# A change to a kernel

A Trainium2 kernel in Tile. Each change is traced through the code before it is run; then its result is given, and at the end why.

## The inputs

From the reference program:

~~~python
D_MODEL = 1024
BATCH = 1
SEQ = 256
DEPTH = 1
CHUNK = 64
D_RNN = 1024
RNN_BLOCKS = 16
RNN_BLOCK_DIM = D_RNN // RNN_BLOCKS
CONV_WIDTH = 4
LRU_C = 8.0
N_HEADS = 16
N_KV_HEADS = 4
HEAD_DIM = 64
D_ATTN = N_HEADS * HEAD_DIM
D_KV = N_KV_HEADS * HEAD_DIM
IDX_HEADS = 8
IDX_DIM = 64
TOPK_MAX = 256
D_FF = 4 * D_MODEL
N_BRANCHES = 2
EPS = 1e-6
SPLITS = (D_RNN, D_RNN, D_ATTN, D_KV, D_KV, IDX_HEADS * IDX_DIM, IDX_DIM, IDX_HEADS, N_BRANCHES * D_MODEL)
D_IN = D_RNN + D_RNN + D_ATTN + D_KV + D_KV + IDX_HEADS * IDX_DIM + IDX_DIM + IDX_HEADS + N_BRANCHES * D_MODEL
ATTN_HEADS = 4
QK_DIM = 64
V_DIM = 2 * QK_DIM
ATTN_WIDTH = ATTN_HEADS * V_DIM
ROPE_DIM = QK_DIM // 4
ROPE_THETA = 500000.0
Q_BLOCK = 128
HYENA_WIDTH = D_MODEL // 2
HYENA_ORDER = 2
FILTER_BANDS = 16
FILTER_EMB = 2 * FILTER_BANDS + 1
FILTER_HIDDEN = 64
DECAY_TARGET = 1e-2
FAST_DECAY_PCT = 0.3
SLOW_DECAY_PCT = 1.5
Q_COLS = ATTN_HEADS * 2 * QK_DIM
K_COLS = ATTN_HEADS * 2 * QK_DIM
def setup_inputs(seed=0):
    out = dict(first_inputs(seed))
    for name, value in second_inputs(seed + 1).items():
        if name != "x":
            out[name + "_2"] = value
    return out
def setup_inputs(seed=0):
    import zlib
    import numpy as np
    out = dict(_drawn_inputs(seed))
    spreads = {}
    factors = {'norm1_w': 2.788,
     'rg_ba': 8.0,
     'rg_bx': 8.0,
     'q_norm_w': 8.0,
     'k_norm_w': 8.0,
     'idx_k_norm_w': 3.891,
     'gate_b': 8.0,
     'norm2_w': 2.713,
     'norm1_g_2': 6.416,
     'short_conv_b_2': 8.0,
     'q_norm_g_2': 35.842,
     'k_norm_g_2': 42.098,
     'lambda_q1_2': 64.0,
     'lambda_k1_2': 32.542,
     'lambda_q2_2': 6.429,
     'lambda_k2_2': 200.0,
     'subln_g_2': 58.568,
     'filt_w1_2': 3.664,
     'filt_b1_2': 8.0,
     'filt_w2_2': 3.409,
     'filt_b2_2': 8.0,
     'filt_w3_2': 3.402,
     'filt_b3_2': 8.0,
     'filt_w_out_2': 3.257,
     'filt_freq_2': 8.0,
     'norm2_g_2': 23.841}
    for name, (base, spread) in spreads.items():
        noise = np.random.default_rng([zlib.crc32(name.encode()), seed]).standard_normal(out[name].shape)
        drawn = base * np.exp(spread * noise) if base else spread * noise
        out[name] = __import__('jax').numpy.asarray(drawn.astype(out[name].dtype))
    for name, factor in factors.items():
        out[name] = (out[name] * factor).astype(out[name].dtype)
    return out
~~~

## The kernel

This version passes the check below.

~~~python
import math
from contextlib import ExitStack
import numpy as np
import concourse.bacc as _bacc
import concourse.bass as bass
import concourse.bass_utils as _bass_utils
import concourse.tile as _tile
from concourse import mybir
F32 = mybir.dt.float32
F32R = mybir.dt.float32r
U32 = mybir.dt.uint32
AF = mybir.ActivationFunctionType
OP = mybir.AluOpType
AX = mybir.AxisListType
P = 128
T = 256
D = 1024
EPS = 1e-6
NEG = -3.0e38
PICKED = -3.4e38
BIG = 1e30
NS = 11
NR = 5
TWO_PI = 2.0 * math.pi
CW1 = 6.28125
CW2 = 0.0019350051879882812
CW3 = TWO_PI - CW1 - CW2
MAGIC = 12582912.0
PI_LO = 3.1415925
GELU_C = math.sqrt(2.0 / math.pi)
def shape_constants():
    f32 = np.float32
    pos = np.arange(T)
    inv = (f32(500000.0) ** (-np.arange(0, 16, 2, dtype=f32) / f32(16))).astype(f32)
    ang = (pos.astype(f32)[:, None] * inv[None, :]).astype(f32)
    cos, sin = np.cos(ang).astype(f32), np.sin(ang).astype(f32)
    small = np.zeros((P, 452), f32)
    small[:, 0:128] = np.eye(P)
    cs = np.concatenate([cos, cos], 1)
    sn = np.concatenate([-sin, sin], 1)
    for t in range(2):
        small[:, 128 + 16 * t:144 + 16 * t] = cs[t * P:(t + 1) * P]
        small[:, 160 + 16 * t:176 + 16 * t] = sn[t * P:(t + 1) * P]
        small[:, 192 + t] = np.arange(P) + t * P
    small[:, 196:452] = np.arange(T)[None, :]
    k = np.arange(256)
    th = 2.0 * np.pi * ((pos[:, None] * k[None, :]) % 512) / 512.0
    fm = np.concatenate([np.cos(th), -np.sin(th)], 1)
    alt = np.where(pos % 2 == 0, 1.0, -1.0)
    fm[:, 256] = alt
    g = np.zeros((512, 256))
    g[0:256] = 2.0 * np.cos(th).T
    g[256:512] = -2.0 * np.sin(th).T
    g[0] = 1.0
    g[256] = alt
    g /= 512.0
    fg = np.zeros((P, 2048), f32)
    fg[:, 0:1024] = fm.reshape(2, P, 512).transpose(1, 0, 2).reshape(P, 1024)
    fg[:, 1024:2048] = g.reshape(4, P, 256).transpose(1, 0, 2).reshape(P, 1024)
    tt = (pos.astype(f32) / f32(255)).astype(f32)
    deltas = np.abs(np.linspace(math.log(1e-2) / 1.5, math.log(1e-2) / 0.3, 512)).astype(f32)
    dec = np.exp(-tt[:, None] * deltas[None, :]).astype(f32)
    dec = dec.reshape(2, P, 512).transpose(1, 0, 2).reshape(P, 1024).copy()
    bands = np.linspace(1e-4, 15, 16).astype(f32)
    a2 = ((f32(2.0 * math.pi / T) * pos.astype(f32))[:, None] * bands[None, :]).astype(f32)
    emb = np.concatenate([tt[:, None], np.cos(a2).astype(f32), -np.sin(a2).astype(f32)], 1)
    delta = np.zeros((16, 16, 32), f32)
    for e in range(16):
        delta[e, e] = 1.0
    return {
        "c_small": small,
        "c_fg": fg,
        "c_decay": dec.astype(f32),
        "c_emb": np.ascontiguousarray(emb.T.astype(f32)),
        "c_delta": delta.reshape(16, 512),
    }
def lay_out(a):
    rows = []
    for nm in ("norm1_w", "conv_w", "conv_b", "rg_ba", "rg_bx", "rg_lambda", "gate_b", "norm2_w", "norm1_g_2",
               "short_conv_w_2", "short_conv_b_2", "hyena_skip_2", "norm2_g_2", "subln_g_2"):
        rows.append(a[nm].reshape(-1, P))
    for nm in ("q_norm_w", "k_norm_w", "idx_k_norm_w", "filt_freq_2", "filt_b1_2", "filt_b2_2", "filt_b3_2"):
        rows.append(np.concatenate([a[nm].reshape(1, 64)] * 2, 1))
    blocks = np.zeros((2, 64, 2, 8, 2, 64), np.float32)
    for g, nm in enumerate(("rg_wa", "rg_wx")):
        w = a[nm].reshape(8, 2, 64, 64)
        for h in range(2):
            blocks[h, :, g, :, h, :] = w[:, h].transpose(1, 0, 2)
    return {
        "vectors": np.ascontiguousarray(np.concatenate(rows, 0).T),
        "rows": np.concatenate([a[nm].reshape(1, 64) for nm in (
            "q_norm_g_2", "k_norm_g_2", "lambda_q1_2", "lambda_k1_2", "lambda_q2_2", "lambda_k2_2")], 0),
        "gate_blocks": blocks.reshape(P, 2048),
    }
_PACKED = ("norm1_w", "conv_w", "conv_b", "rg_ba", "rg_bx", "rg_lambda", "gate_b", "norm2_w", "norm1_g_2",
           "short_conv_w_2", "short_conv_b_2", "hyena_skip_2", "norm2_g_2", "subln_g_2", "q_norm_w", "k_norm_w",
           "idx_k_norm_w", "filt_freq_2", "filt_b1_2", "filt_b2_2", "filt_b3_2", "q_norm_g_2", "k_norm_g_2",
           "lambda_q1_2", "lambda_k1_2", "lambda_q2_2", "lambda_k2_2", "rg_wa", "rg_wx")
def host_arrays(inputs):
    a = {k: np.asarray(v) for k, v in inputs.items()}
    out = {k: v for k, v in a.items() if k not in _PACKED}
    out.update(lay_out(a))
    out.update(shape_constants())
    return out
def build(tc, I, out, dbg=None):
    nc = tc.nc
    ve, ac, te, po, sy = nc.vector, nc.scalar, nc.tensor, nc.gpsimd, nc.sync
    es = ExitStack()
    cst = es.enter_context(tc.tile_pool(name="cst", bufs=1))
    sb = es.enter_context(tc.tile_pool(name="sb", bufs=1))
    psum = es.enter_context(tc.tile_pool(name="ps", bufs=1, space=bass.MemoryType.PSUM))
    dump = dbg if dbg is not None else (lambda *a: None)
    mark = (lambda n: None) if dbg is None else dbg.mark
    def slot(name, dt=F32):
        return sb.tile([P, 2048], dt, name=name, tag="S", bufs=NS)
    def bank(tag="mm"):
        return psum.tile([P, 512], F32, name="bk_" + tag, tag=tag, bufs={"mm": 3, "ac": 5}[tag])
    def col(n, name, bufs=4):
        return sb.tile([P, n], F32, name=name, tag="col%d" % n, bufs=bufs)
    def v3(ap, n):
        return ap.rearrange("p (a b) -> p a b", b=n)
    def bc(ap, axis, n):
        return ap.unsqueeze(axis).to_broadcast([*ap.shape[:axis], n, *ap.shape[axis:]])
    def f(ap):
        return ap.bitcast(F32)
    def mm(o, l, r, start=True, stop=True):
        te.matmul(o, l, r, start=start, stop=stop)
    x_t = slot("x_t")
    xv = x_t.rearrange("p (t d) -> p t d", t=2)
    for t in range(2):
        sy.dma_start(xv[:, t, :], I["x"][0, t * P:(t + 1) * P, :])
    cs = cst.tile([P, 452], F32, name="cs")
    ac.dma_start(cs, I["c_small"])
    idt = cs[:, 0:128]
    vec = cst.tile([P, 176], F32, name="vec")
    ac.dma_start(vec, I["vectors"])
    c1, c2 = vec[:, 0:96], vec[:, 96:176]
    bcr = cst.tile([P, 6, 64], F32, name="bcr")
    po.dma_start(bcr, bass.AP(tensor=I["rows"].tensor, offset=I["rows"].offset, ap=[[0, P], [64, 6], [1, 64]]))
    pieces = []
    def add_fm(key, w, c0, n=2, nk=8):
        for i in range(n):
            pieces.append(((key, i), w[:, c0 + 256 * i:c0 + 256 * (i + 1)].rearrange("(k p) n -> p k n", p=P)))
    def add_tm(key, w, c0, nk=8):
        for h in range(nk // 4):
            pieces.append(((key, h), w[512 * h:512 * (h + 1), c0:c0 + 512].rearrange("(k p) n -> p k n", p=P)))
    w_in, w_in2 = I["w_in"][0], I["w_in_2"][0]
    add_tm("kv", w_in, 3072)
    pieces.append((("ikw", 0), w_in[:, 4096:4168].rearrange("(k p) n -> p k n", p=P)))
    add_fm("iq", w_in, 3584)
    add_tm("q0", w_in, 2048)
    add_tm("q1", w_in, 2560)
    for i in range(4):
        add_fm("rx%d" % i, w_in, 256 * i, 1)
        add_fm("rg%d" % i, w_in, 1024 + 256 * i, 1)
    add_fm("g0", w_in, 4168, 4)
    add_fm("g1", w_in, 5192, 4)
    add_fm("wor", I["w_o_rnn"][0], 0, 4)
    add_fm("woa", I["w_o_attn"][0], 0, 4)
    add_tm("wo0", I["w_out"][0], 0)
    add_tm("wo1", I["w_out"][0], 512)
    wfi, wfo = I["w_ff_in"][0], I["w_ff_out"][0]
    def add_fo(i):
        pieces.append((("fo", i), wfo[256 * i:256 * (i + 1), :].rearrange("(k p) n -> p k n", p=P)))
    for i in range(16):
        pieces.append((("fi", i), wfi[:, 256 * i:256 * (i + 1)].rearrange("(k p) n -> p k n", p=P)))
        if i:
            add_fo(i - 1)
    add_fo(15)
    add_tm("q2", w_in2, 0)
    add_tm("k2", w_in2, 512)
    add_tm("v2", w_in2, 1024)
    add_fm("hz", w_in2, 1536)
    add_fm("h1", w_in2, 2048)
    add_fm("h2", w_in2, 2560)
    add_fm("ga", w_in2, 3072, 4)
    add_fm("gh", w_in2, 4096, 4)
    for key, nm in (("wba", "w_branch_attn_2"), ("wbh", "w_branch_hyena_2")):
        for i in range(2):
            pieces.append(((key, i), I[nm][0][:, 512 * i:512 * (i + 1)].rearrange("(k p) n -> p k n", p=P)))
    add_tm("w20", I["w_out_2"][0], 0)
    add_tm("w21", I["w_out_2"][0], 512)
    for e in range(16):
        for key, nm in (("eg", "w_gate_2"), ("eu", "w_up_2"), ("ed", "w_down_2")):
            for i in range(4):
                pieces.append(((key, e, i), I[nm][0, e, 256 * i:256 * (i + 1), :]
                               .rearrange("(k p) n -> p k n", p=P)))
    index = {k: i for i, (k, _) in enumerate(pieces)}
    first_expert = index["eg", 0, 0]
    n_s = NS - 3
    ring = ["S"] * (n_s - 1) + ["R"] * NR + ["S"]
    cycle = ["wh", "wl", "wh", "wl"] + ["S"] * n_s + ["R"] * NR
    while len(ring) < len(pieces) - first_expert:
        ring += cycle
    loaded = {}
    state = {"next": 0}
    def preload(last):
        while state["next"] <= min(last, len(pieces) - 1):
            i = state["next"]
            k, src = pieces[i]
            tag = "R" if i < first_expert else ring[i - first_expert]
            t = sb.tile([P, 2048], F32, name="w_%d" % i, tag=tag, bufs={"S": NS, "R": NR, "wh": 2, "wl": 2}[tag])
            n = src.shape[1] * src.shape[2]
            tv = t[:, 0:n].rearrange("p (k n) -> p k n", n=src.shape[2])
            sy.dma_start(tv, src)
            loaded[k] = tv
            state["next"] += 1
    def piece(key):
        i = index[key]
        preload(min(i + NR - 1, first_expert - 1) if i < first_expert else i + len(cycle) - 1)
        return loaded.pop(key)
    def split(key):
        raw = piece(key)
        k, n = raw.shape[1], raw.shape[2]
        th = sb.tile([P, 2048], F32R, name="wh", tag="wh", bufs=2)
        tl = sb.tile([P, 2048], F32R, name="wl", tag="wl", bufs=2)
        h = th[:, 0:k * n].rearrange("p (k n) -> p k n", n=n)
        l = tl[:, 0:k * n].rearrange("p (k n) -> p k n", n=n)
        with tc.high_priority():
            ac.copy(h, raw)
            ve.tensor_tensor(l, raw, f(h), OP.subtract)
        return h, l
    def fm(key, x, ps=None, nblk=2):
        h, l = split(key)
        xh, xl = x
        nk = h.shape[1]
        res = []
        for b0 in range(0, h.shape[2] // P, 2):
            ps = bank()
            for b in range(2):
                o = ps[:, b * T:(b + 1) * T]
                cc = slice((b0 + b) * P, (b0 + b + 1) * P)
                for k in range(nk):
                    mm(o, h[:, k, cc], xh[:, k, :], k == 0, False)
                    mm(o, h[:, k, cc], xl[:, k, :], False, False)
                    mm(o, l[:, k, cc], xh[:, k, :], False, k == nk - 1)
            res.append(ps)
        return res
    def tm(key, x, tag="mm"):
        xh, xl = x
        pst = [bank(tag), bank(tag)]
        for half in range(2):
            h, l = split((key, half))
            for k in range(4):
                kk = 4 * half + k
                for t in range(2):
                    ts = slice(t * P, (t + 1) * P)
                    mm(pst[t], xh[:, kk, ts], h[:, k, :], kk == 0, False)
                    mm(pst[t], xh[:, kk, ts], l[:, k, :], False, False)
                    mm(pst[t], xl[:, kk, ts], h[:, k, :], False, kk == 7)
        return pst
    def pair(name):
        th, tl = slot(name + "h", F32R), slot(name + "l", F32R)
        return v3(th, T), v3(tl, T)
    zero = cst.tile([P, 1], F32, name="zero")
    ve.memset(zero, 0.0)
    mhalf = cst.tile([P, 8], F32, name="mhalf")
    ve.memset(mhalf, -0.5)
    ebase = cst.tile([P, 8], F32, name="ebase")
    ve.memset(ebase, math.e)
    def rsqrt_mean(ss, n, cnt):
        ms = col(n, "ms")
        ve.tensor_scalar(ms, ss, 1.0 / cnt, EPS, OP.mult, OP.add)
        rs = col(n, "rs")
        po.tensor_tensor(rs, ms, mhalf[:, 0:n], OP.pow)
        return rs
    def norm_t(xt, w, name):
        xs = slot(name + "s")
        xsv = xs.rearrange("p (t d) -> p t d", t=2)
        ss = col(2, "ss")
        for t in range(2):
            ac.activation(xsv[:, t, :], xt[:, t, :], AF.Square, accum_out=ss[:, t:t + 1])
        rs = rsqrt_mean(ss, 2, D)
        ac.activation(xsv[:, 0, :], xt[:, 0, :], AF.Copy, scale=rs[:, 0:1])
        ve.tensor_scalar(xsv[:, 1, :], xt[:, 1, :], rs[:, 1:2], None, OP.mult)
        h, l = pair(name)
        for j in range(4):
            ps = bank("ac")
            for b in range(2):
                for t in range(2):
                    k = 2 * j + b
                    te.transpose(ps[:, b * T + t * P:b * T + (t + 1) * P], xsv[:, t, k * P:(k + 1) * P], idt)
            for b in range(2):
                k = 2 * j + b
                pb = ps[:, b * T:(b + 1) * T]
                ac.activation(h[:, k, :], pb, AF.Copy, scale=w[:, k:k + 1])
                ve.scalar_tensor_tensor(l[:, k, :], pb, w[:, k:k + 1], f(h[:, k, :]), OP.mult, OP.subtract)
        return h, l
    mark("norm1")
    u = norm_t(xv, c1[:, 0:8], "u")
    mark("kv+idx proj")
    ph1 = ExitStack()
    p1 = ph1.enter_context(tc.tile_pool(name="p1", bufs=1))
    def a2(name):
        return p1.tile([P, 512], F32, name=name, tag="a2", bufs=6)
    def rt(name, dt=F32):
        return p1.tile([P, 512], dt, name=name, tag="r2", bufs=12)
    wab = slot("wab")
    wabv = wab.rearrange("p (g k n) -> p g k n", g=2, k=8)
    po.dma_start(wab, I["gate_blocks"])
    negqk = cst.tile([P, 1], F32, name="negqk")
    ve.tensor_tensor(negqk, c2[:, 73:74], c2[:, 74:75], OP.mult)
    ve.tensor_scalar(negqk, negqk, -0.125, None, OP.mult)
    kvt = slot("kvt")
    kdup = kvt[:, 0:1024].rearrange("p (g t) -> p g t", g=4)
    v_tok = kvt[:, 1024:1536].rearrange("p (t d) -> p t d", t=2)
    ikdup = kvt[:, 1536:1792]
    pst = tm("kv", u)
    for t in range(2):
        ts = slice(t * P, (t + 1) * P)
        ac.copy(v_tok[:, t, :], pst[t][:, 256:512])
        kd = a2("kd")
        ac.activation(kd[:, 0:256], pst[t][:, 0:256], AF.Square)
        ss = col(4, "ssk")
        ve.tensor_reduce(ss, v3(kd[:, 0:256], 64), AX.X, OP.add)
        rs = rsqrt_mean(ss, 4, 64)
        kn = a2("kn")
        ve.tensor_tensor(kn.rearrange("p (g r d) -> p g r d", g=4, r=2), bc(v3(pst[t][:, 0:256], 64), 2, 2),
                         bc(bc(rs, 2, 2), 3, 64), OP.mult)
        ps = bank("ac")
        for g in range(4):
            te.transpose(ps[:, g * P:(g + 1) * P], kn[:, g * P:(g + 1) * P], idt)
        ac.activation(kdup[:, :, ts], v3(ps, P), AF.Copy, scale=negqk[:, 0:1])
    h, l = split(("ikw", 0))
    ps = bank()
    iws = cst.tile([P, 2, 8], F32, name="iws")
    for t in range(2):
        ts = slice(t * P, (t + 1) * P)
        for k in range(8):
            o = ps[:, t * 72:(t + 1) * 72]
            mm(o, u[0][:, k, ts], h[:, k, :], k == 0, False)
            mm(o, u[0][:, k, ts], l[:, k, :], False, False)
            mm(o, u[1][:, k, ts], h[:, k, :], False, k == 7)
    ve.tensor_scalar(iws, v3(ps[:, 0:144], 72)[:, :, 64:72], 64 ** -0.5 * 8 ** -0.5, None, OP.mult)
    sq = a2("sqi")
    ac.activation(v3(sq[:, 0:128], 64), v3(ps[:, 0:144], 72)[:, :, 0:64], AF.Square)
    ss = col(2, "ssi")
    ve.tensor_reduce(ss, v3(sq[:, 0:128], 64), AX.X, OP.add)
    rs = rsqrt_mean(ss, 2, 64)
    ikn = a2("ikn")
    iknv = ikn[:, 0:256].rearrange("p (t r d) -> p t r d", t=2, r=2)
    ve.tensor_tensor(iknv, bc(v3(ps[:, 0:144], 72)[:, :, 0:64], 2, 2), bc(bc(rs, 2, 2), 3, 64), OP.mult)
    ps = bank("ac")
    for t in range(2):
        te.transpose(ps[:, t * P:(t + 1) * P], ikn[:, t * P:(t + 1) * P], idt)
    ac.activation(ikdup, ps[:, 0:256], AF.Copy, scale=c2[:, 75:76])
    iqt = slot("iqt")
    iqv = v3(iqt[:, 0:1024], T)
    for i in range(2):
        ps, = fm(("iq", i), u)
        ac.copy(iqt[:, i * 512:(i + 1) * 512], ps)
    mark("idx")
    spans = ((0, 128), (128, 384))
    sc = p1.tile([P, 384], F32, name="sc", tag="sc", bufs=1)
    mb = p1.tile([P, 384], F32, name="mb", tag="mb", bufs=1)
    ve.memset(sc, 0.0)
    for hd in range(8):
        mp = slice((hd % 2) * 64, (hd % 2 + 1) * 64)
        ps = bank("ac")
        for t, (c0, c1_) in enumerate(spans):
            mm(ps[:, c0:c1_], iqv[mp, hd // 2, t * P:(t + 1) * P], ikdup[mp, 0:c1_ - c0])
        rel = a2("rel")
        ac.activation(rel[:, 0:384], ps[:, 0:384], AF.Relu)
        for t, (c0, c1_) in enumerate(spans):
            ve.scalar_tensor_tensor(sc[:, c0:c1_], rel[:, c0:c1_], iws[:, t, hd:hd + 1], sc[:, c0:c1_], OP.mult, OP.add)
    for t, (c0, c1_) in enumerate(spans):
        ve.memset(sc[0:64, c1_ - 64:c1_], NEG)
        for r in range(8):
            m8 = col(8, "m8")
            ve.max(m8, sc[:, c0:c1_])
            ve.match_replace(sc[:, c0:c1_], m8, sc[:, c0:c1_], PICKED)
    ve.tensor_scalar(mb, sc, -3.35e38, BIG, OP.is_gt, OP.mult)
    mark("q")
    qt = slot("qt")
    qv = v3(qt, T)
    for c in range(2):
        pst = tm("q%d" % c, u, ("ac", "mm")[c])
        for t in range(2):
            sq = a2("sqq")
            ac.activation(sq, pst[t], AF.Square)
            ss = col(8, "ssq")
            ve.tensor_reduce(ss, v3(sq, 64), AX.X, OP.add)
            rs = rsqrt_mean(ss, 8, 64)
            qn = a2("qn")
            ve.tensor_tensor(v3(qn, 64), v3(pst[t], 64), bc(rs, 2, 64), OP.mult)
            ps = bank("ac")
            for b in range(4):
                te.transpose(ps[:, b * P:(b + 1) * P], qn[:, b * P:(b + 1) * P], idt)
            ac.copy(qv[:, 4 * c:4 * c + 4, t * P:(t + 1) * P], v3(ps, P))
    mark("attn1")
    ya = pair("ya")
    for hp in range(8):
        g = hp // 2
        pts = []
        for m in range(2):
            mp = slice(m * 64, (m + 1) * 64)
            ps = bank("ac")
            pr = a2("pr")
            mn = col(2, "mn")
            sm = col(2, "sm")
            for t, (c0, c1_) in enumerate(spans):
                mm(ps[:, c0:c1_], qv[mp, hp, t * P:(t + 1) * P], kdup[mp, g, 0:c1_ - c0])
            for t, (c0, c1_) in enumerate(spans):
                pm = pr[:, c0:c1_]
                ve.tensor_tensor_reduce(pm, ps[:, c0:c1_], mb[:, c0:c1_], 1.0, 3.0e38, OP.add, OP.min, mn[:, t:t + 1])
                ac.activation(pm, pm, AF.Exp, scale=-1.0, bias=mn[:, t:t + 1], accum_out=sm[:, t:t + 1])
            ri = col(2, "ri")
            ve.reciprocal(ri, sm)
            for t, (c0, c1_) in enumerate(spans):
                po.tensor_scalar(pr[:, c0:c1_], pr[:, c0:c1_], ri[:, t:t + 1], None, OP.mult)
            ps = bank("ac")
            for j in range(3):
                te.transpose(ps[:, j * P:(j + 1) * P], pr[:, j * P:(j + 1) * P], idt)
            pt = a2("pt")
            ac.copy(pt[:, 0:384], ps[:, 0:384])
            pts.append(pt)
        ps = bank("ac")
        for m in range(2):
            o = ps[m * 64:(m + 1) * 64]
            mm(o[:, 0:256], v_tok[:, 0, g * 64:(g + 1) * 64], pts[m][:, 0:256], True, False)
            mm(o[:, 128:256], v_tok[:, 1, g * 64:(g + 1) * 64], pts[m][:, 256:384], False, True)
        ac.copy(ya[0][:, hp, :], ps[:, 0:256])
        ve.tensor_tensor(ya[1][:, hp, :], ps[:, 0:256], f(ya[0][:, hp, :]), OP.subtract)
    dump("yaH", f(ya[0]))
    mark("rnn")
    hb = cst.tile([P, 32], F32, name="hb")
    ve.tensor_scalar(hb[:, 0:16], c1[:, 48:64], 0.5, None, OP.mult)
    ve.tensor_scalar(hb[:, 16:32], c1[:, 72:88], 0.5, None, OP.mult)
    lam = c1[:, 64:72]
    sp = cst.tile([P, 8], F32, name="sp")
    la = col(8, "la")
    lz = col(8, "lz")
    ve.tensor_scalar(la, lam, -1.0, None, OP.mult)
    ve.tensor_tensor(lz, la, lam, OP.min)
    po.tensor_tensor(lz, ebase, lz, OP.pow)
    lw = col(8, "lw")
    ve.tensor_scalar(lw, lz, 2.0, None, OP.add)
    ve.reciprocal(lw, lw)
    ve.tensor_tensor(lz, lz, lw, OP.mult)
    ve.tensor_tensor(lw, lz, lz, OP.mult)
    ve.memset(sp, 1.0 / 19.0)
    for j in (17, 15, 13, 11, 9, 7, 5, 3, 1):
        ve.tensor_tensor(sp, sp, lw, OP.mult)
        ve.tensor_scalar(sp, sp, 1.0 / j, None, OP.add)
    ve.tensor_tensor(sp, sp, lz, OP.mult)
    ve.tensor_scalar(sp, sp, 2.0, None, OP.mult)
    ve.tensor_scalar(la, la, 0.0, None, OP.max)
    ve.tensor_tensor(sp, sp, la, OP.add)
    ve.tensor_scalar(sp, sp, 2.0, None, OP.mult)
    sp2 = cst.tile([P, 8], F32, name="sp2")
    ve.tensor_scalar(sp2, sp, -2.0, None, OP.mult)
    yr = pair("yr")
    for i in range(4):
        ps, = fm(("rx%d" % i, 0), u)
        xp = p1.tile([P, 2, 259], F32, name="xp", tag="xp", bufs=2)
        ve.memset(xp[:, :, 0:3], 0.0)
        ac.copy(xp[:, :, 3:259], v3(ps, T))
        xc = rt("xc")
        for b in range(2):
            k = 2 * i + b
            xb = xc[:, b * T:(b + 1) * T]
            ve.tensor_scalar(xb, xp[:, b, 0:T], c1[:, 8 + k:9 + k], c1[:, 40 + k:41 + k], OP.mult, OP.add)
            for j in range(1, 4):
                ve.scalar_tensor_tensor(xb, xp[:, b, j:j + T], c1[:, 8 + 8 * j + k:9 + 8 * j + k], xb, OP.mult, OP.add)
        tr, ti, ea = rt("tr"), rt("ti"), rt("ea")
        for g, to in enumerate((tr, ti)):
            ps = bank()
            for b in range(2):
                k = 2 * i + b
                mm(ps[:, b * T:(b + 1) * T], wabv[:, g, k, :], xc[:, b * T:(b + 1) * T])
            for b in range(2):
                k = 2 * i + b
                ac.activation(to[:, b * T:(b + 1) * T], ps[:, b * T:(b + 1) * T], AF.Tanh, scale=0.5,
                              bias=hb[:, 8 * g + k:8 * g + k + 1])
        for b in range(2):
            k = 2 * i + b
            bs = slice(b * T, (b + 1) * T)
            ac.activation(ea[:, bs], tr[:, bs], AF.Exp, scale=sp2[:, k:k + 1], bias=sp2[:, k:k + 1])
            ac.activation(tr[:, bs], tr[:, bs], AF.Tanh, scale=sp[:, k:k + 1], bias=sp[:, k:k + 1])
        ve.scalar_tensor_tensor(ti, ti, 1.0, xc, OP.add, OP.mult)
        ve.tensor_scalar(ea, ea, 0.5, 0.5, OP.mult, OP.add)
        dd = rt("dd")
        ve.scalar_tensor_tensor(dd, tr, 1.0, ea, OP.add, OP.mult)
        ve.scalar_tensor_tensor(dd, dd, 2.0, ea, OP.subtract, OP.mult)
        ac.activation(tr, tr, AF.Sqrt)
        ve.tensor_tensor(ti, ti, tr, OP.mult)
        ve.tensor_tensor(ti, ti, dd, OP.mult)
        ve.tensor_scalar(dd, dd, -2.0, -1.0, OP.mult, OP.add)
        hh = rt("hh")
        for b in range(2):
            bs = slice(b * T, (b + 1) * T)
            ve.tensor_tensor_scan(hh[:, bs], dd[:, bs], ti[:, bs], 0.0, OP.mult, OP.add)
        ps, = fm(("rg%d" % i, 0), u)
        gl = rt("gl")
        ac.activation(gl, ps, AF.Square)
        ac.activation(gl, gl, AF.Copy, scale=0.044715, bias=1.0)
        ve.tensor_tensor(gl, ps, gl, OP.mult)
        ac.activation(gl, gl, AF.Tanh, scale=GELU_C)
        ve.scalar_tensor_tensor(gl, gl, 1.0, ps, OP.add, OP.mult)
        ve.scalar_tensor_tensor(hh, hh, -0.5, gl, OP.mult, OP.mult)
        dump("yr%d" % i, hh)
        yo = yr[0][:, 2 * i:2 * i + 2, :]
        ac.copy(yo, v3(hh, T))
        ve.tensor_tensor(yr[1][:, 2 * i:2 * i + 2, :], v3(hh, T), f(yo), OP.subtract)
    mark("gates1")
    def gate_tiles(key, bias):
        g = slot(key)
        for i in range(4):
            ps, = fm((key, i), u)
            if bias is None:
                ac.activation(g[:, i * 512:(i + 1) * 512], ps, AF.Tanh, scale=0.5)
            else:
                for b in range(2):
                    k = 2 * i + b
                    ac.activation(g[:, k * T:(k + 1) * T], ps[:, b * T:(b + 1) * T], AF.Tanh, scale=0.5,
                                  bias=bias[:, k:k + 1])
        return g
    def gated_sum(ga, gb, ka, xa, kb, xb, name, tmp):
        m = slot(name + "m")
        mo = pair(name)
        per = 4 if xa[0].shape[1] == 8 else 2
        for i in range(per):
            for j, ps in enumerate(fm((ka, i), xa)):
                c = slice((i * (4 // per) + j) * 512, (i * (4 // per) + j + 1) * 512)
                ve.scalar_tensor_tensor(m[:, c], ga[:, c], 1.0, ps, OP.add, OP.mult)
        for i in range(per):
            for j, ps in enumerate(fm((kb, i), xb)):
                ii = i * (4 // per) + j
                c = slice(ii * 512, (ii + 1) * 512)
                mt = tmp("mt")
                ve.scalar_tensor_tensor(mt, gb[:, c], 1.0, ps, OP.add, OP.mult)
                po.tensor_tensor(mt, mt, m[:, c], OP.add)
                ho = mo[0][:, 2 * ii:2 * ii + 2, :]
                ac.activation(ho, v3(mt, T), AF.Copy, scale=0.5)
                ve.scalar_tensor_tensor(mo[1][:, 2 * ii:2 * ii + 2, :], v3(mt, T), 0.5, f(ho), OP.mult, OP.subtract)
        return mo
    g0 = gate_tiles("g0", hb[:, 16:24])
    g1 = gate_tiles("g1", hb[:, 24:32])
    mo = gated_sum(g0, g1, "wor", yr, "woa", ya, "mo", rt)
    dump("moH", f(mo[0]))
    def project_out(key, x, res, name):
        xo = slot(name)
        xov = xo.rearrange("p (t d) -> p t d", t=2)
        for c in range(2):
            pst = tm("%s%d" % (key, c), x)
            cc = slice(c * 512, (c + 1) * 512)
            for t in range(2):
                ve.tensor_tensor(xov[:, t, cc], pst[t], res[:, t, cc], OP.add)
        return xov
    mark("wout1")
    x_r = slot("x_r")
    xv = x_r.rearrange("p (t d) -> p t d", t=2)
    for t in range(2):
        sy.dma_start(xv[:, t, :], I["x"][0, t * P:(t + 1) * P, :])
    x1 = project_out("wo", mo, xv, "x1")
    dump("x1", x1)
    mark("norm2+ff")
    u = norm_t(x1, c1[:, 88:96], "uf")
    x2t = slot("x2")
    x2 = x2t.rearrange("p (t d) -> p t d", t=2)
    mark("filter")
    fg = slot("fg")
    po.dma_start(fg, I["c_fg"])
    fmat = fg[:, 0:1024].rearrange("p (t s) -> p t s", t=2)
    gmat = fg[:, 1024:2048].rearrange("p (s t) -> p s t", s=4)
    dct = slot("dct")
    po.dma_start(dct[:, 0:1024], I["c_decay"])
    dec = dct[:, 0:1024].rearrange("p (t c) -> p t c", t=2)
    emb = dct[0:33, 1024:1280]
    po.dma_start(emb, I["c_emb"])
    fw = dct[0:64, 1280:1472]
    po.dma_start(fw[0:33, 0:64], I["filt_w1_2"][0])
    po.dma_start(fw[:, 64:128], I["filt_w2_2"][0])
    po.dma_start(fw[:, 128:192], I["filt_w3_2"][0])
    fwo = slot("fwo")
    po.dma_start(fwo[0:64, :], I["filt_w_out_2"][0])
    hid = emb
    for li in range(3):
        kk = 33 if li == 0 else 64
        ps = bank()
        mm(ps[0:64, 0:T], fw[0:kk, li * 64:(li + 1) * 64], hid)
        ar = rt("ar")
        a, q = ar[0:64, 0:T], ar[0:64, T:2 * T]
        ve.tensor_scalar(a, ps[0:64, 0:T], c2[0:64, 77 + li:78 + li], c2[0:64, 76:77], OP.add, OP.mult)
        ve.tensor_scalar(q, a, 1.0 / TWO_PI, MAGIC, OP.mult, OP.add)
        ve.tensor_scalar(q, q, MAGIC, None, OP.subtract)
        for cw in (CW1, CW2, CW3):
            ve.scalar_tensor_tensor(a, q, -cw, a, OP.mult, OP.add)
        ve.tensor_scalar(a, a, PI_LO, -PI_LO, OP.min, OP.max)
        hid = rt("hid")[0:64, 0:T]
        ac.activation(hid, a, AF.Sin)
    dump("hid", hid)
    sds = []
    for n in range(2):
        sd = slot("sd")
        sdv = sd.rearrange("p (s t c) -> p s t c", s=2, t=2)
        sds.append(sdv)
        for t in range(2):
            fs = []
            for dr in range(2):
                ps = bank()
                mm(ps, hid[:, t * P:(t + 1) * P], fwo[0:64, (2 * n + dr) * 512:(2 * n + dr + 1) * 512])
                ft = rt("ft")
                ve.tensor_tensor(ft, ps, dec[:, t, :], OP.mult)
                if dr == 1 and t == 0:
                    ve.memset(ft[0:1, :], 0.0)
                fs.append(ft)
            po.tensor_tensor(sdv[:, 0, t, :], fs[0], fs[1], OP.add)
            po.tensor_tensor(sdv[:, 1, t, :], fs[0], fs[1], OP.subtract)
    mark("ff")
    acc = [[bank("ac") for _ in range(2)] for _ in range(2)]
    def ff_in(i):
        ps, = fm(("fi", i), u)
        r = rt("fr")
        ac.activation(r, ps, AF.Relu)
        ve.scalar_tensor_tensor(r, ps, 0.0, r, OP.max, OP.mult)
        h, l = rt("fh", F32R), rt("fl", F32R)
        ac.copy(h, r)
        po.tensor_tensor(l, r, f(h), OP.subtract)
        return v3(h, T), v3(l, T)
    def ff_out(i, x):
        h, l = split(("fo", i))
        for k in range(2):
            for t in range(2):
                ts = slice(t * P, (t + 1) * P)
                for c in range(2):
                    cc = slice(c * 512, (c + 1) * 512)
                    first, last = i == 0 and k == 0, i == 15 and k == 1
                    mm(acc[t][c], x[0][:, k, ts], h[:, k, cc], first, False)
                    mm(acc[t][c], x[0][:, k, ts], l[:, k, cc], False, False)
                    mm(acc[t][c], x[1][:, k, ts], h[:, k, cc], False, last)
    cur = ff_in(0)
    for i in range(16):
        nxt = ff_in(i + 1) if i < 15 else None
        ff_out(i, cur)
        cur = nxt
    for t in range(2):
        for c in range(2):
            cc = slice(c * 512, (c + 1) * 512)
            ve.tensor_tensor(x2[:, t, cc], acc[t][c], x1[:, t, cc], OP.add)
    dump("x2", x2)
    ph1.close()
    ph2 = ExitStack()
    p1 = ph2.enter_context(tc.tile_pool(name="p2", bufs=1))
    def b2(name, dt=F32):
        return p1.tile([P, 512], dt, name=name, tag="b2", bufs=12)
    mark("norm3")
    u = norm_t(x2, c2[:, 0:8], "u2")
    mark("filterB")
    spa, spb = slot("spa"), slot("spb")
    hy = [None, slot("hy1")]
    spav = spa.rearrange("p (n j c) -> p n j c", n=2, j=2)
    spbv = spb.rearrange("p (n j c) -> p n j c", n=2, j=2)
    spnv = hy[1][:, 1024:2048].rearrange("p (n c) -> p n c", n=2)
    for n in range(2):
        sdv = sds[n]
        for j in range(2):
            for s, dst in ((0, spav), (1, spbv)):
                ps = bank()
                for t in range(2):
                    c0 = s * 256 + j * P
                    mm(ps, fmat[:, t, c0:c0 + P], sdv[:, s, t, :], t == 0, t == 1)
                ac.copy(dst[:, n, j, :], ps)
                if s == 0 and j == 0:
                    ac.copy(spnv[:, n, :], ps)
        ve.memset(spbv[0:1, n, 0, :], 0.0)
        ps = bank()
        for t in range(2):
            mm(ps[0:1, :], fmat[:, t, 256:257], sdv[:, 0, t, :], t == 0, t == 1)
        ac.copy(spnv[0:1, n, :], ps[0:1, :])
    dump("spa", spa)
    mark("qkv2")
    qk = slot("qk")
    qkv = qk.rearrange("p (s h t) -> p s h t", s=2, h=4)
    vz = slot("vz")
    v2 = vz[:, 0:1024].rearrange("p (t d) -> p t d", t=2)
    zt = vz[:, 1024:2048].rearrange("p (t c) -> p t c", t=2)
    ve.tensor_scalar(bcr[:, 0, :], bcr[:, 0, :], 0.125, None, OP.mult)
    for s, key in enumerate(("q2", "k2")):
        pst = tm(key, u, ("mm", "ac")[s])
        for t in range(2):
            sq = b2("sq2")
            ac.activation(sq, pst[t], AF.Square)
            ss = col(8, "ss2")
            ve.tensor_reduce(ss, v3(sq, 64), AX.X, OP.add)
            rs = rsqrt_mean(ss, 8, 64)
            qn = b2("qn2")
            qn3 = v3(qn, 64)
            ve.tensor_tensor(qn3, v3(pst[t], 64), bc(rs, 2, 64), OP.mult)
            po.tensor_tensor(qn3, qn3, bc(bcr[:, s, :], 1, 8), OP.mult)
            ra = p1.tile([P, 2, 8, 16], F32, name="ra", tag="ra", bufs=2)
            cos, sin = cs[:, 128 + 16 * t:144 + 16 * t], cs[:, 160 + 16 * t:176 + 16 * t]
            po.tensor_tensor(ra[:, 0], qn3[:, :, 0:16], bc(cos, 1, 8), OP.mult)
            po.tensor_tensor(ra[:, 1, :, 0:8], qn3[:, :, 8:16], bc(sin[:, 0:8], 1, 8), OP.mult)
            po.tensor_tensor(ra[:, 1, :, 8:16], qn3[:, :, 0:8], bc(sin[:, 8:16], 1, 8), OP.mult)
            po.tensor_tensor(qn3[:, :, 0:16], ra[:, 0], ra[:, 1], OP.add)
            ps = bank("ac")
            for b in range(4):
                te.transpose(ps[:, b * P:(b + 1) * P], qn[:, b * P:(b + 1) * P], idt)
            ac.copy(qkv[:, s, :, t * P:(t + 1) * P], v3(ps, P))
    dump("qk", qk)
    pst = tm("v2", u)
    for t in range(2):
        ac.copy(v2[:, t, :], pst[t])
    lp = p1.tile([P, 2, 64], F32, name="lp", tag="lp", bufs=1)
    ve.tensor_tensor(lp, bcr[:, 2:6:2, :], bcr[:, 3:6:2, :], OP.mult)
    ls = col(2, "ls")
    ve.tensor_reduce(ls, lp, AX.X, OP.add)
    po.tensor_tensor(ls, ebase[:, 0:2], ls, OP.pow)
    lamt = cst.tile([P, 1], F32, name="lamt")
    ve.tensor_tensor(lamt, ls[:, 0:1], ls[:, 1:2], OP.subtract)
    ve.tensor_scalar(lamt, lamt, 0.8 - 0.6 * math.exp(0.0), None, OP.add)
    mark("attn2")
    ot = slot("ot", F32R)
    oh, ol = v3(ot[:, 0:1024], T), v3(ot[:, 1024:2048], T)
    g8 = cst.tile([P, 1], F32, name="g8")
    ve.tensor_scalar(g8, c2[:, 72:73], 0.8, None, OP.mult)
    pso = [bank("ac"), bank("ac")]
    for h in range(4):
        prs, nms, sms = [], [], []
        for m in range(2):
            mp = slice(m * 64, (m + 1) * 64)
            ps = bank("ac")
            for t in range(2):
                mm(ps[:, t * T:(t + 1) * T], qkv[mp, 0, h, t * P:(t + 1) * P], qkv[mp, 1, h, :])
            nm = col(2, "nm")
            ve.tensor_reduce(nm, v3(ps, T), AX.X, OP.max, negate=True)
            pr = b2("pr2")
            sm = col(2, "sm2")
            for t in range(2):
                ms = slice(t * T, (t + 1) * T)
                ac.activation(pr[:, ms], ps[:, ms], AF.Exp, bias=nm[:, t:t + 1], accum_out=sm[:, t:t + 1])
            ve.reciprocal(sm, sm)
            prs.append(pr)
            sms.append(sm)
        ve.tensor_scalar(sms[1], sms[1], lamt[:, 0:1], None, OP.mult)
        pt = bank("ac")
        for t in range(2):
            ms = slice(t * T, (t + 1) * T)
            po.tensor_scalar(prs[1][:, ms], prs[1][:, ms], sms[1][:, t:t + 1], None, OP.mult)
            ve.scalar_tensor_tensor(prs[0][:, ms], prs[0][:, ms], sms[0][:, t:t + 1], prs[1][:, ms], OP.mult,
                                    OP.subtract)
            for kt in range(2):
                te.transpose(pt[:, kt * T + t * P:kt * T + (t + 1) * P],
                             prs[0][:, t * T + kt * P:t * T + (kt + 1) * P], idt)
        at = b2("at")
        ac.copy(at, pt)
        for t in range(2):
            for kt in range(2):
                mm(pso[t][:, h * P:(h + 1) * P], at[:, kt * T + t * P:kt * T + (t + 1) * P],
                   v2[:, kt, h * P:(h + 1) * P], kt == 0, kt == 1)
    for t in range(2):
        sq = b2("sq3")
        ac.activation(sq, pso[t], AF.Square)
        ss = col(4, "ss3")
        ve.tensor_reduce(ss, v3(sq, P), AX.X, OP.add)
        rs = rsqrt_mean(ss, 4, P)
        on = b2("on")
        ve.tensor_tensor(v3(on, P), v3(pso[t], P), bc(rs, 2, P), OP.mult)
        ps = bank("ac")
        for b in range(4):
            te.transpose(ps[:, b * P:(b + 1) * P], on[:, b * P:(b + 1) * P], idt)
        hs = oh[:, :, t * P:(t + 1) * P]
        ac.activation(hs, v3(ps, P), AF.Copy, scale=g8[:, 0:1])
        ve.scalar_tensor_tensor(ol[:, :, t * P:(t + 1) * P], v3(ps, P), g8[:, 0:1], f(hs), OP.mult, OP.subtract)
    dump("oh", f(oh))
    mark("hyproj")
    hy[0] = slot("hy0")
    hyv = [v3(hy[0], T)[:, 0:4], v3(hy[0], T)[:, 4:8], v3(hy[1], T)[:, 0:4]]
    for j, key in enumerate(("hz", "h1", "h2")):
        for i in range(2):
            ps, = fm((key, i), u)
            xp = p1.tile([P, 2, 258], F32, name="xp2", tag="xp", bufs=2)
            ve.memset(xp[:, :, 0:1], 0.0)
            ve.memset(xp[:, :, 257:258], 0.0)
            ac.copy(xp[:, :, 1:257], v3(ps, T))
            for b in range(2):
                k = 4 * j + 2 * i + b
                o = hyv[j][:, 2 * i + b, :]
                ve.tensor_scalar(o, xp[:, b, 0:T], c2[:, 8 + k:9 + k], c2[:, 44 + k:45 + k], OP.mult, OP.add)
                for jj in (1, 2):
                    ve.scalar_tensor_tensor(o, xp[:, b, jj:jj + T], c2[:, 8 + 12 * jj + k:9 + 12 * jj + k], o,
                                            OP.mult, OP.add)
    mark("hyena")
    ht = slot("ht", F32R)
    hh_, hl_ = v3(ht[:, 0:1024], T), v3(ht[:, 1024:2048], T)
    z = hyv[0]
    for n in range(2):
        for t in range(2):
            ps = bank("ac")
            for b in range(4):
                te.transpose(ps[:, b * P:(b + 1) * P], z[:, b, t * P:(t + 1) * P], idt)
            ac.copy(zt[:, t, :], ps)
        yv = [b2("yt") for _ in range(4)]
        for j in range(2):
            pr_, pi_ = bank("ac"), bank("ac")
            for s, ps in ((0, pr_), (1, pi_)):
                for t in range(2):
                    c0 = s * 256 + j * P
                    mm(ps, fmat[:, t, c0:c0 + P], zt[:, t, :], t == 0, t == 1)
            aj = spav[:, n, j, :]
            bj = spbv[:, n, j, :]
            aj2 = spnv[:, n, :] if j == 0 else aj
            t1, t2 = b2("t1"), b2("t2")
            ve.tensor_tensor(t1, pr_, aj, OP.mult)
            ve.tensor_tensor(t2, pi_, bj, OP.mult)
            po.tensor_tensor(yv[j], t1, t2, OP.subtract)
            t1, t2 = b2("t3"), b2("t4")
            ve.tensor_tensor(t1, pr_, bj, OP.mult)
            ve.tensor_tensor(t2, pi_, aj2, OP.mult)
            po.tensor_tensor(yv[2 + j], t1, t2, OP.add)
        for i in range(2):
            ps = bank("ac")
            for b in range(2):
                for s in range(4):
                    mm(ps[:, b * T:(b + 1) * T], yv[s][:, (2 * i + b) * P:(2 * i + b + 1) * P], gmat[:, s, :], s == 0,
                       s == 3)
            for b in range(2):
                k = 2 * i + b
                zb = z[:, k, :]
                ve.scalar_tensor_tensor(zb, zb, c2[:, 56 + 4 * n + k:57 + 4 * n + k], ps[:, b * T:(b + 1) * T], OP.mult,
                                        OP.add)
            zz = z[:, 2 * i:2 * i + 2, :]
            ve.tensor_tensor(zz, zz, hyv[1 + n][:, 2 * i:2 * i + 2, :], OP.mult)
            if n == 1:
                ho = hh_[:, 2 * i:2 * i + 2, :]
                ac.copy(ho, zz)
                po.tensor_tensor(hl_[:, 2 * i:2 * i + 2, :], zz, f(ho), OP.subtract)
    dump("z", z)
    mark("gates2")
    ga = gate_tiles("ga", None)
    gh = gate_tiles("gh", None)
    mo = gated_sum(ga, gh, "wba", (oh, ol), "wbh", (hh_, hl_), "mo2", b2)
    mark("wout2")
    preload(first_expert - 1)
    preload(first_expert + n_s + NR - 2)
    x3 = project_out("w2", mo, x2, "x3")
    dump("x3", x3)
    mark("router")
    wr = p1.tile([P, 8, 16], F32, name="wr", tag="wr", bufs=1)
    po.dma_start(wr, I["w_router_2"][0].rearrange("(k p) e -> p k e", p=P))
    po.tensor_tensor(wr, wr, bc(c2[:, 64:72], 2, 16), OP.mult)
    dlt = b2("dlt")[0:16].rearrange("e (f s) -> e f s", f=16)
    po.dma_start(dlt, I["c_delta"].rearrange("e (f s) -> e f s", f=16))
    xs = sb.tile([P, 2048], F32, name="xs", tag="wh", bufs=2)
    xsv = xs.rearrange("p (t d) -> p t d", t=2)
    ss = col(2, "ssr")
    for t in range(2):
        ac.activation(xsv[:, t, :], x3[:, t, :], AF.Square, accum_out=ss[:, t:t + 1])
    rs = rsqrt_mean(ss, 2, D)
    xt = sb.tile([P, 2048], F32, name="xt", tag="wl", bufs=2)
    xtv = v3(xt, T)
    for j in range(4):
        ps = bank("ac")
        for b in range(2):
            for t in range(2):
                k = 2 * j + b
                te.transpose(ps[:, b * T + t * P:b * T + (t + 1) * P], x3[:, t, k * P:(k + 1) * P], idt)
        if j % 2:
            ve.tensor_copy(xt[:, j * 512:(j + 1) * 512], ps)
        else:
            ac.copy(xt[:, j * 512:(j + 1) * 512], ps)
    ps = bank()
    for k in range(8):
        mm(ps[0:16, 0:T], wr[:, k, :], xtv[:, k, :], k == 0, k == 7)
    lt = b2("lt")[0:16, 0:T]
    ve.tensor_copy(lt, ps[0:16, 0:T])
    ps = bank()
    for t in range(2):
        te.transpose(ps[:, t * 16:(t + 1) * 16], lt[:, t * P:(t + 1) * P], idt[0:16, 0:16])
    lg = p1.tile([P, 2, 16], F32, name="lg", tag="lg", bufs=1)
    ve.tensor_tensor(lg, v3(ps[:, 0:32], 16), bc(rs, 2, 16), OP.mult)
    dump("lg", lg)
    nm = col(2, "nmr")
    ve.tensor_reduce(nm, lg, AX.X, OP.max, negate=True)
    sm = col(2, "smr")
    for t in range(2):
        ac.activation(lg[:, t, :], lg[:, t, :], AF.Exp, bias=nm[:, t:t + 1], accum_out=sm[:, t:t + 1])
    ve.reciprocal(sm, sm)
    ve.tensor_tensor(lg, lg, bc(sm, 2, 16), OP.mult)
    ps = bank()
    for t in range(2):
        te.transpose(ps[0:16, t * P:(t + 1) * P], lg[:, t, :], idt)
    af = b2("af")[0:16, 0:T]
    ve.tensor_copy(af, ps[0:16, 0:T])
    gv = p1.tile([16, 32], F32, name="gv", tag="gv", bufs=1)
    gi = p1.tile([16, 32], U32, name="gi", tag="gi", bufs=1)
    for r in range(4):
        s8 = slice(8 * r, 8 * r + 8)
        ve.max(gv[:, s8], af)
        ve.max_index(gi[:, s8], gv[:, s8], af)
        if r < 3:
            ve.match_replace(af, gv[:, s8], af, -1.0)
    gf = p1.tile([16, 32], F32, name="gf", tag="gf", bufs=1)
    ve.tensor_copy(gf, gi)
    dump("gf", gf)
    gx = [b2("gx0")[0:16], b2("gx1")[0:16]]
    for j, src in enumerate((gf, gv)):
        ve.tensor_tensor(gx[j].rearrange("e (f s) -> e f s", f=16), dlt, bc(src, 1, 16), OP.mult)
    one16 = p1.tile([16, P], F32, name="one16", tag="one16", bufs=1)
    ve.memset(one16, 1.0)
    ps = bank()
    mm(ps, one16, gx[0])
    ohv = [b2("oh0", F32R), b2("oh1", F32R)]
    for t in range(2):
        ve.tensor_scalar(ohv[t], ps, cs[:, 192 + t:193 + t], None, OP.is_equal)
    ps = bank()
    for j in range(2):
        for g in range(4):
            mm(ps[:, 4 * j + g:4 * j + g + 1], gx[j][:, g * P:(g + 1) * P], one16[:, 0:1])
    gc = p1.tile([P, 8], F32, name="gc", tag="gc", bufs=1)
    ve.tensor_copy(gc, ps[:, 0:8])
    oht = p1.tile([P, 4, T], F32, name="oht", tag="oht", bufs=1)
    for g in range(4):
        po.tensor_scalar(oht[:, g, :], cs[:, 196:452], gc[:, g:g + 1], gc[:, 4 + g:5 + g], OP.is_equal, OP.mult)
    xh, xl = sb.tile([P, 2048], F32R, name="xhr", tag="wh", bufs=2), sb.tile([P, 2048], F32R, name="xlr", tag="wl", bufs=2)
    xhv, xlv = xh.rearrange("p (t d) -> p t d", t=2), xl.rearrange("p (t d) -> p t d", t=2)
    for t in range(2):
        ac.activation(xsv[:, t, :], x3[:, t, :], AF.Copy, scale=rs[:, t:t + 1])
        ac.copy(xhv[:, t, :], xsv[:, t, :])
        po.tensor_tensor(xlv[:, t, :], xsv[:, t, :], f(xhv[:, t, :]), OP.subtract)
    xin = [slot("xin0"), slot("xin1")]
    for k in range(8):
        ps = bank()
        for t in range(2):
            mm(ps, xhv[:, t, k * P:(k + 1) * P], ohv[t], t == 0, False)
            mm(ps, xlv[:, t, k * P:(k + 1) * P], ohv[t], False, t == 1)
        dst = xin[k // 4][:, (k % 4) * 512:(k % 4 + 1) * 512]
        if k % 2:
            ve.tensor_scalar(dst, ps, c2[:, 64 + k:65 + k], None, OP.mult)
        else:
            ac.activation(dst, ps, AF.Copy, scale=c2[:, 64 + k:65 + k])
    mark("experts")
    acc = [[bank("ac") for _ in range(2)] for _ in range(2)]
    eo = None
    for e in range(16):
        gu = []
        for key in ("eg", "eu"):
            ps = bank()
            for i in range(4):
                w = piece((key, e, i))
                for k in range(2):
                    kk = 2 * i + k
                    xs_ = xin[kk // 4][:, (kk % 4) * 512 + e * 32:(kk % 4) * 512 + (e + 1) * 32]
                    for j in range(4):
                        te.matmul(ps[32 * j:32 * j + 32, 0:T], xs_, w[:, k, j * T:(j + 1) * T], start=kk == 0,
                                  stop=kk == 7, skip_group_check=True)
            gu.append(ps)
        hs = b2("hs")
        ac.activation(hs[:, 0:T], gu[0][:, 0:T], AF.Silu)
        ve.tensor_tensor(hs[:, 0:T], gu[1][:, 0:T], hs[:, 0:T], OP.mult)
        ps = bank("ac")
        for m in range(2):
            te.transpose(ps[:, m * P:(m + 1) * P], hs[:, m * P:(m + 1) * P], idt)
        hT = b2("hT")
        ac.copy(hT[:, 0:T], ps[:, 0:T])
        ps = bank()
        for i in range(4):
            w = piece(("ed", e, i))
            for k in range(2):
                kk = 2 * i + k
                xs_ = hT[:, (kk % 2) * P + (kk // 2) * 32:(kk % 2) * P + (kk // 2) * 32 + 32]
                for j in range(4):
                    te.matmul(ps[32 * j:32 * j + 32, 0:T], xs_, w[:, k, j * T:(j + 1) * T], start=kk == 0,
                              stop=kk == 7, skip_group_check=True)
        q = e % 4
        if q == 0:
            eo = [b2("eo0"), b2("eo1")]
        for j in range(4):
            eng = ve.tensor_copy if j % 2 else ac.copy
            eng(eo[j // 2][32 * q:32 * q + 32, (j % 2) * T:(j % 2 + 1) * T], ps[32 * j:32 * j + 32, 0:T])
        if q == 3:
            g = e // 4
            for t in range(2):
                for c in range(2):
                    mm(acc[t][c], oht[:, g, t * P:(t + 1) * P], eo[c], g == 0, g == 3)
    for t in range(2):
        for c in range(2):
            o = b2("oo")
            ve.tensor_tensor(o, acc[t][c], x3[:, t, c * 512:(c + 1) * 512], OP.add)
            sy.dma_start(out[0, t * P:(t + 1) * P, c * 512:(c + 1) * 512], o)
    ph2.close()
    es.close()
def kernel(**inputs):
    arrays = host_arrays(inputs)
    nc = _bacc.Bacc("TRN2", target_bir_lowering=False, num_devices=1)
    aps = {k: nc.dram_tensor("in_%s_dram" % k, a.shape, mybir.dt.from_np(a.dtype), kind="ExternalInput").ap()
           for k, a in arrays.items()}
    out = nc.dram_tensor("out_0_dram", (1, T, D), F32, kind="ExternalOutput").ap()
    with _tile.TileContext(nc) as tc:
        build(tc, aps, out)
    nc.finalize()
    r = _bass_utils.run_bass_kernel_spmd(nc, [{"in_%s_dram" % k: a for k, a in arrays.items()}], core_ids=[0])
    return r.results[0]["out_0_dram"]
~~~

## The check

Each version is built for the chip and then run in the instruction-level simulator with its race detector on. The run must end, and the outputs must be finite and agree with the reference within bounds. A version can fail by a data race, a semaphore race, a deadlock, NaN or inf, wrong values, a read of memory that it has not written, or a refusal by the build. The simulator fills memory that was never written with NaN and refuses most reads of bytes that still belong to an earlier tile. Tile gives a tile its slot at its first write; tiles of one tag take their slots in the order in which the code first writes them, while other ready work may be reordered; a deadlock over slots is found when the kernel is built. The race detector takes semaphore waits and drains, with what follows from them, as order. Queue order serves between TensorE's matmuls and transposes, except in the row-tile case below; on another engine it does not order a compute instruction's write after an earlier compute instruction's read, whatever the distance. It also counts as data races, when nothing orders them, two engines on one PSUM bank and 32-partition quadrant, reads included; two matmuls from different row tiles of one tiling mode into one bank and quadrant; and two Pool instructions in which different Q7 cores both read or both write the same 16 partitions, the cores being counted from each operand's start partition. A wait on an engine's compute instruction covers its earlier compute instructions. Most reads of SBUF or PSUM bytes last written under another tensor's name are refused, padding included.

## Change 1, to the kernel above

~~~diff
--- before.py
+++ after.py
@@ -114,8 +114,8 @@
     def slot(name, dt=F32):
         return sb.tile([P, 2048], dt, name=name, tag="S", bufs=NS)
     def bank(tag="mm"):
-        return psum.tile([P, 512], F32, name="bk_" + tag, tag=tag, bufs={"mm": 3, "ac": 5}[tag])
-    def col(n, name, bufs=4):
+        return psum.tile([P, 512], F32, name="bk_" + tag, tag=tag, bufs={"mm": 3, "ac": 4, "rn": 1}[tag])
+    def col(n, name, bufs=16):
         return sb.tile([P, n], F32, name=name, tag="col%d" % n, bufs=bufs)
     def v3(ap, n):
         return ap.rearrange("p (a b) -> p a b", b=n)
@@ -294,7 +294,7 @@
     def a2(name):
         return p1.tile([P, 512], F32, name=name, tag="a2", bufs=6)
     def rt(name, dt=F32):
-        return p1.tile([P, 512], dt, name=name, tag="r2", bufs=12)
+        return p1.tile([P, 512], dt, name=name, tag="r2", bufs=11)
     wab = slot("wab")
     wabv = wab.rearrange("p (g k n) -> p g k n", g=2, k=8)
     po.dma_start(wab, I["gate_blocks"])
@@ -407,7 +407,7 @@
             ri = col(2, "ri")
             ve.reciprocal(ri, sm)
             for t, (c0, c1_) in enumerate(spans):
-                po.tensor_scalar(pr[:, c0:c1_], pr[:, c0:c1_], ri[:, t:t + 1], None, OP.mult)
+                ve.tensor_scalar(pr[:, c0:c1_], pr[:, c0:c1_], ri[:, t:t + 1], None, OP.mult)
             ps = bank("ac")
             for j in range(3):
                 te.transpose(ps[:, j * P:(j + 1) * P], pr[:, j * P:(j + 1) * P], idt)
@@ -464,7 +464,7 @@
                 ve.scalar_tensor_tensor(xb, xp[:, b, j:j + T], c1[:, 8 + 8 * j + k:9 + 8 * j + k], xb, OP.mult, OP.add)
         tr, ti, ea = rt("tr"), rt("ti"), rt("ea")
         for g, to in enumerate((tr, ti)):
-            ps = bank()
+            ps = bank("rn")
             for b in range(2):
                 k = 2 * i + b
                 mm(ps[:, b * T:(b + 1) * T], wabv[:, g, k, :], xc[:, b * T:(b + 1) * T])
@@ -949,7 +949,7 @@
         hs = b2("hs")
         ac.activation(hs[:, 0:T], gu[0][:, 0:T], AF.Silu)
         ve.tensor_tensor(hs[:, 0:T], gu[1][:, 0:T], hs[:, 0:T], OP.mult)
-        ps = bank("ac")
+        ps = bank("rn")
         for m in range(2):
             te.transpose(ps[:, m * P:(m + 1) * P], hs[:, m * P:(m + 1) * P], idt)
         hT = b2("hT")
~~~

### Trace

1. Hunks in order.
   - `bank`: tag "ac" goes from 5 to 4 PSUM banks, and a new tag "rn" has 1; "mm" keeps 3.
   - `col`: default bufs goes from 4 to 16 for tags col2, col4 and col8.
   - `rt`: tag "r2" goes from 12 to 11 slots of 2048 bytes.
   - attn1: the in-place scaling of `pr` by `ri` moves from `po` to `ve`.
   - rnn: the gate matmuls' `ps` moves from "mm" to "rn".
   - experts: the bank of the `hs` transposes moves from "ac" to "rn".

2. PSUM total. 3 + 4 + 1 = 8 banks of 2 KiB, which is all 16 KiB of a partition. The dict has a key for each tag used, so no lookup fails. It fits.

3. SBUF total, small tiles rounded to 32 bytes.
   - sb: S 11 × 8192 = 90112, R 5 × 8192 = 40960, wh and wl 4 × 8192 = 32768, sum 163840.
   - cst: 1824 + 704 + 1536, plus 448 for the small ones, is 4512.
   - cols: 3 tags × 16 × 32 = 1536 (384 before).
   - p1: a2 12288, r2 11 × 2048 = 22528, sc and mb 3072, xp 2 × 2080 = 4160, sum 42048.
   - The sum is 211936, against about 208 KiB. The old sum was 163840 + 4512 + 384 + 44096 = 212832, so the new one is 896 lower.
   - p2: b2 24576, xp about 4160, ra 2048, oht 4096 and about 2200 of small tiles, near 37 KB, is below p1. Space closes.

4. Do four "ac" banks suffice in ff? `acc` takes four at their first writes in `ff_out(0, ...)`. Until the four `x2` additions, the code uses only `bank()` in `ff_in`, which is "mm". The earlier "ac" tiles, from `norm_t` "uf", are freed by their `h` and `l` reads, which do not depend on `acc`. The later `norm_t(x2, ...)` is written after the additions in code order. No cycle.

5. Do four suffice in experts? `acc` is first written at e = 3, g = 0, and held until after e = 15. With the old line `ps = bank("ac")`, the e = 4 transposes would find no slot. That line is now `bank("rn")`, and `ac.copy(hT[:, 0:T], ps[:, 0:T])` frees the bank each trip. For e = 1 and 15 the transpose's bank waits only for the previous trip's copy, which comes earlier in the chain. The "mm" banks are two for `gu` and one for the down product, three as before.

6. Other "ac" peaks. In attn2, `pso` holds two from h = 0. The m = 0 and m = 1 scores take the other two, and `pt` needs one of them: the m = 0 scores are released by their reduce and two Exps, none of which needs `pt`. The q2/k2 part: two `pst` plus one transpose bank is 3. q, c = 0: also 3. hyena: `pr_` and `pi_` for j = 0, then j = 1, is 4, freed by multiplies. The final part of attn2: `pso` plus one. All close.

7. "rn" in rnn with one bank. g = 0 writes two halves, and two Tanh activations read them into `tr`. g = 1 waits for those and writes into `ti`. Those activations need only `hb` and the r2 slot of `tr`. Each matmul is single, start and stop both true, so clearing bits in the bank loses no partial sum. For i = 3 the pattern is the same.

8. Does r2 with 11 slots block? The rnn body holds xc, tr, ti, ea, dd, hh and gl, which is 7. Filter holds `hid`, `ar` or two `ft`, at most about 4. ff holds fh and fl of `cur`, plus r, fh and fl of the next, which is 5. Each is below 11, and a further trip only waits for readers that need no later slot.

9. The engine move. `ve.tensor_scalar(pr[...], pr[...], ri[:, t:t+1], None, OP.mult)` is fp32, SBUF to SBUF, with a pointer scalar from `ve.reciprocal(ri, sm)`. Could `ri` be read stale? The Trainium skill's VectorE page says a same-engine read of a fresh [P,1] statistic needs a semaphore; Tile tracks this read-after-write and emits the wait. Input and output overlap exactly, so the two-port split writes only positions it has read. All operands start at partition 0, and the instruction has one tensor input. Exp writes `pr` on ScalarE before it and the transposes read it after, both tracked. The values are the same product.

10. Row tiles. Score matmuls with `mp` at partition 0 and 64 in attn1, idx and attn2 use separate banks for each half. With 4 banks, reuse comes sooner, but the reuse waits for the readers of the old tile, which waited for its matmuls. No two row tiles meet unordered in a bank.

11. `col` at 16 only delays reuse; every column is written in full before its read (`accum_out` for t = 0 and 1, reduces over all n). No unwritten bytes.

12. Weighing. No step finds a fault. The riskiest place is the `acc` group holding all four "ac" banks in experts, closed by `ps = bank("rn")`. Next is the space sum, closed by the r2 cut to 11. The forecast is a pass.

Verdict before the run: it passes the check (chance of passing: 93 in 100).

### Result

The version passed the check.

## Why change 1 passed

A near version deadlocked:

~~~text
DeadlockException: Deadlock detected!
Tile bk_ac_7224 (needed by I-7225, InstMatmult from kernel.py::954) is waiting for a slot of tag 'ac' of pool 'ps' (bufs=4); all of that tag's slots are held by bk_ac_6581, bk_ac_6582, bk_ac_6583, bk_ac_6584.
Tile w_170_7240 (needed by I-7241, InstDMACopy from kernel.py::205) is waiting for a slot of tag 'S' of pool 'sb' (bufs=11); all of that tag's slots are held by w_153_7042, w_154_7052, w_155_7062, w_165_7181, w_166_7191, w_167_7201, w_168_7211, w_169_7230, x3_6293, xin0_6531, xin1_6532.
[cut]
~~~

From that version to this one:

~~~diff
--- before.py
+++ after.py
@@ -950,5 +950,5 @@
         ac.activation(hs[:, 0:T], gu[0][:, 0:T], AF.Silu)
         ve.tensor_tensor(hs[:, 0:T], gu[1][:, 0:T], hs[:, 0:T], OP.mult)
-        ps = bank("ac")
+        ps = bank("rn")
         for m in range(2):
             te.transpose(ps[:, m * P:(m + 1) * P], hs[:, m * P:(m + 1) * P], idt)
~~~

The easiest place to break is `experts`. Tag "ac" now has 4 banks, and `acc` takes all four at its first write, `mm(acc[t][c], oht[:, g, ...], eo[c], g == 0, g == 3)` at e = 3. It holds them until the additions after e = 15. Any "ac" tile first written between those points that the later `acc` matmuls depend on can never get a slot, because the release of `acc` lies behind the blocked work. The line that keeps this right is `ps = bank("rn")` before the transposes of `hs`. That tag's one bank is freed each trip by `ac.copy(hT[:, 0:T], ps[:, 0:T])`.

The near version differs only in that line, which read `ps = bank("ac")`. Its message names `bk_ac_7224` waiting on "ac" with `bufs=4`, all held by `bk_ac_6581` to `bk_ac_6584`, four tiles that match `acc`. The waiting weight tile `w_170_7240` is likely a consequence: ring slots stay held behind the stalled matmuls.

In the kernel before the change the same line was safe, since "ac" had 5 banks: four for `acc` and one for the transposes. The deciding rule, that a tile waits for a free slot of its tag, comes from the message and the stated slot rule. PSUM having 8 banks comes from the Trainium skill's PSUM page: 3 + 4 + 1 fills it.

The trace in hindsight. The forecast was right. Step 5 decided it: it found that `acc` holds all four banks from e = 3, that "the e = 4 transposes would find no slot" under the old line, and that "rn" closes this. The near run bears out the held banks. Recounted: 8 PSUM banks, 211936 bytes against about 208 KiB, 896 below the old 212832, 7 "r2" tiles in rnn, 5 in ff. The pass settles, for the build and simulator, the space sum of step 3, the single "rn" bank in rnn of step 7 and the VectorE scaling of `pr` in step 9. Behaviour on a chip was not run.

To carry over. When a PSUM tag loses a bank, find each group of that tag held across a loop and check that no tile of the tag is first written inside its span unless a bank is left over; here the four `acc` banks leave none.
